# A change to a kernel

A Trainium2 kernel in raw Bass. Each change is traced through the code before it is run; then its result is given, and at the end why.

## The inputs

From the reference program:

~~~python
D_MODEL = 1024
BATCH = 1
SEQ = 1024
DEPTH = 2
DEC_BATCH = 8
DEC_SEQ = 8
PAST_LEN = 1024
PAGE_SIZE = 128
N_A_LAYERS = DEPTH // 2
N_B_LAYERS = DEPTH - N_A_LAYERS
N_HEADS = 16
HEAD_DIM = D_MODEL // N_HEADS
CONV_WIDTH = 3
D_FF = -(-8 * D_MODEL // (3 * 256)) * 256
PLE_DIM = 256
Q_BLOCK = 128
EPS = 1e-6
FORGET_BIAS_INIT = 3.0
kernel_name = "yoco_shortconv_forgetting_attn_step"
_drawn_inputs = setup_inputs
def setup_inputs(seed: int = 0) -> dict:
    key = jax.random.key(seed)
    ks = jax.random.split(key, 28)
    n_pages = PAST_LEN // PAGE_SIZE
    n_used = DEC_BATCH * n_pages
    n_pool = n_used + n_used // 4
    def nrm(k, shape, scale):
        return jax.random.normal(k, shape, jnp.float32) * scale
    return {
        'x_prompt': nrm(ks[0], (BATCH, SEQ, D_MODEL), 1.0),
        'x_sample': nrm(ks[1], (DEC_BATCH, DEC_SEQ, D_MODEL), 1.0),
        'state_conv': nrm(ks[2], (N_A_LAYERS, DEC_BATCH, CONV_WIDTH - 1, D_MODEL), 1.0),
        'cache_k': nrm(ks[3], (n_pool, PAGE_SIZE, N_HEADS, HEAD_DIM), 1.0),
        'cache_v': nrm(ks[4], (n_pool, PAGE_SIZE, N_HEADS, HEAD_DIM), 1.0),
        'cache_logf': jax.nn.log_sigmoid(FORGET_BIAS_INIT + nrm(ks[5], (n_pool, PAGE_SIZE, N_HEADS), 1.0)),
        'page_table': jax.random.permutation(ks[6], n_pool)[:n_used].reshape(DEC_BATCH, n_pages).astype(jnp.int32),
        'p_prompt': nrm(ks[7], (DEPTH, BATCH, SEQ, PLE_DIM), 1.0),
        'p_sample': nrm(ks[8], (DEPTH, DEC_BATCH, DEC_SEQ, PLE_DIM), 1.0),
        'norm_g': 1.0 + nrm(ks[9], (DEPTH, 4, D_MODEL), 0.02),
        'w_in': nrm(ks[10], (N_A_LAYERS, D_MODEL, 3 * D_MODEL), D_MODEL ** -0.5),
        'w_conv': nrm(ks[11], (N_A_LAYERS, CONV_WIDTH, D_MODEL), CONV_WIDTH ** -0.5),
        'w_out': nrm(ks[12], (N_A_LAYERS, D_MODEL, D_MODEL), D_MODEL ** -0.5),
        'g_kv': 1.0 + nrm(ks[13], (D_MODEL,), 0.02),
        'w_k': nrm(ks[14], (D_MODEL, D_MODEL), D_MODEL ** -0.5),
        'w_v': nrm(ks[15], (D_MODEL, D_MODEL), D_MODEL ** -0.5),
        'w_f': nrm(ks[16], (D_MODEL, N_HEADS), D_MODEL ** -0.5),
        'b_f': FORGET_BIAS_INIT + nrm(ks[17], (N_HEADS,), 0.1),
        'w_q': nrm(ks[18], (N_B_LAYERS, D_MODEL, D_MODEL), D_MODEL ** -0.5),
        'w_o': nrm(ks[19], (N_B_LAYERS, D_MODEL, D_MODEL), D_MODEL ** -0.5),
        'w_gate': nrm(ks[20], (DEPTH, D_MODEL, D_FF), D_MODEL ** -0.5),
        'w_up': nrm(ks[21], (DEPTH, D_MODEL, D_FF), D_MODEL ** -0.5),
        'w_down': nrm(ks[22], (DEPTH, D_FF, D_MODEL), D_FF ** -0.5),
        'w_ple': nrm(ks[23], (DEPTH, PLE_DIM, D_MODEL), PLE_DIM ** -0.5),
        'w_ple_gate': nrm(ks[24], (DEPTH, D_MODEL, D_MODEL), D_MODEL ** -0.5),
    }
def setup_inputs(seed=0):
    import zlib
    import numpy as np
    out = dict(_drawn_inputs(seed))
    spreads = {}
    factors = {'g_kv': 2.74}
    for name, (base, spread) in spreads.items():
        noise = np.random.default_rng([zlib.crc32(name.encode()), seed]).standard_normal(out[name].shape)
        drawn = base * np.exp(spread * noise) if base else spread * noise
        out[name] = __import__('jax').numpy.asarray(drawn.astype(out[name].dtype))
    for name, factor in factors.items():
        out[name] = (out[name] * factor).astype(out[name].dtype)
    return out
~~~

## The kernel

This version passes the check below. Parts that the changes do not touch are left out, as marked.

~~~python
from contextlib import ExitStack
import concourse.bass as bass
from concourse import mybir
F32 = mybir.dt.float32
F32R = mybir.dt.float32r
I32 = mybir.dt.int32
ALU = mybir.AluOpType
ACT = mybir.ActivationFunctionType
AX_X = mybir.AxisListType.X
ds = bass.ds
P = 128
D = 1024
C = D // P
SEQ = 1024
NB, NQ = 8, 8
NS = NB * NQ
T = SEQ + NS
# ... lines 18 to 24 left out
TILES = [(0, 384), (384, 384), (768, T - 768)]
NT = len(TILES)
# ... lines 27 to 31 left out
SLAB0, BLK0 = {}, {}
_s = _b = 0
for _name, _ns, _nb in STAGES:
    SLAB0[_name], BLK0[_name] = _s, _b
    _s, _b = _s + _ns, _b + _nb
SLABS, BLKS = _s, _b
# ... lines 38 to 51 stand in the diff
A_H, A_XH, A_XL, A_Y, A_G = (B0 + i * REG for i in range(5))
A_RAW = B0 + 5 * REG
A_WH = A_RAW + RAWS * 4096
A_STG = A_WH + HLS * 4096
A_RB = A_STG + 8192
A_MISC = A_RB + 4352
def trunk(nc, ins, outs):
# ... lines 59 to 65 left out
    def sb(name, shape, dt, off):
        return nc.alloc_sbuf_tensor_at(name, shape, dt, offset=off)
    h = sb("h", [P, C, T], F32, A_H)
    xs_hi = sb("xs_hi", [P, C, T], F32R, A_XH)
    xs_lo = sb("xs_lo", [P, C, T], F32R, A_XL)
    y_mix = sb("y_mix", [P, C, T], F32, A_XH)
# ... lines 72 to 74 left out
    raw = [sb(f"raw{i}", [P, 1024], F32, A_RAW + 4096 * i) for i in range(RAWS)]
    w_hi = [sb(f"w_hi{i}", [P, 1024], F32R, A_WH + 4096 * i) for i in range(HLS)]
    w_lo = [sb(f"w_lo{i}", [P, 1024], F32R, A_RAW + 4096 * i) for i in range(RAWS)]
    bgate = sb("bgate", [P, C, T], F32, A_Y)
    mix_hi = sb("mix_hi", [P, C, T], F32R, A_Y)
    zconv = sb("zconv", [P, C, T], F32, A_G)
    mix_lo = sb("mix_lo", [P, C, T], F32R, A_G)
# ... lines 82 to 86 left out
    vec_nat = sb("vec_nat", [NVEC, D], F32, A_STG + 4096)
    xn = [sb(f"xn{i}", [P, C, 384], F32, A_G + 12288 * i) for i in range(2)]
    sqp = [sb(f"sqp{i}", [P, 2, 384], F32, A_G + 24576 + 3072 * i) for i in range(2)]
    rbB = sb("rbB", [P, T], F32, A_RB)
    ssum = sb("ssum", [P, T], F32, A_STG)
# ... lines 92 to 104 stand in the diff
    off = A_MISC
    def misc(name, shape, dt=F32):
        nonlocal off
        n = 4
        for s in shape[1:]:
            n *= s
        t = sb(name, shape, dt, off)
        off += (n + 31) // 32 * 32
        assert off <= 229344
        return t
    vecT = misc("vecT", [P, C, NVEC])
# ... lines 116 to 121 stand in the diff
    ident_r = sb("ident_r", [P, P], F32R, off + 1024)
    wf_raw = misc("wf_raw", [P, C, H])
    wf_hi = misc("wf_hi", [P, C, H], F32R)
    wf_lo = misc("wf_lo", [P, C, H], F32R)
# ... lines 126 to 165 left out
    v_new = sb("v_new", [NS, D], F32, A_Y + 25696)
    sprobT = sb("sprobT", [P, NPG + 1, P], F32, A_Y + 29792)
    cum = sb("cum", [H, NK], F32, A_RAW + 4096)
# ... lines 169 to 176 stand in the diff
            return ctx.enter_context(nc.semaphore(name))
        def acc(b, t):
            return psum[:, 3 * (b % 2) + t, 0:TILES[t][1]]
        raw_landed = [sem(f"raw_landed{i}") for i in range(RAWS)]
        hi_ready = sem("hi_ready")
        lo_ready = sem("lo_ready")
        slab_used = sem("slab_used")
        acc_ready = sem("acc_ready")
        acc_free = sem("acc_free")
# ... lines 186 to 193 left out
        post_sum = sem("post_sum")
        sq_ready, sq_used = sem("sq_ready"), sem("sq_used")
# ... lines 196 to 201 stand in the diff
        conv_tr, conv_rows_done, conv_stored = sem("conv_tr"), sem("conv_rows_done"), sem("conv_stored")
        y_zero = sem("y_zero")
        sig_ready = sem("sig_ready")
        act_ready, hid_hi_ready, hid_ready = sem("act_ready"), sem("hid_hi_ready"), sem("hid_ready")
# ... lines 206 to 269 left out
        def ready(blk, t, two=False, second=0):
            return blk * NT + (2 * t + second + 1 if two else second * NT + t + 1)
# ... lines 272 to 274 left out
            return b * 21 + 10, b * 11 + 5, b * 10 + 5
        def st_mid(b, first):
# ... lines 277 to 282 stand in the diff
                return w[:, ds(c0, n)].rearrange("(k p) n -> p k n", p=P)
            def load(n, src, k, width, i=None, per=0):
                slot = n % RAWS
# ... lines 286 to 291 left out
            def plain(name, w, skip=0, take=C):
                for m in range(skip, take):
                    load(SLAB0[name] + m, cols(w, m * P), C, P)
# ... lines 295 to 301 left out
            def ffn(name, layer):
                wg, wu, wd = w_gate[layer], w_up[layer], w_down[layer]
                def gate_up(g, n, i=None):
                    for u in range(4):
                        src = (wg, wu)[u % 2]
                        load(n + u, cols(src, g * (2 * P) + (u // 2) * P), C, P, i, 12)
                def down(g, n, i=None):
                    rows = wd[ds(g * (2 * P), 2 * P), :].rearrange("(k p) n -> p k n", p=P)
                    for u in range(2):
                        load(n + u, rows[:, :, u * 512:(u + 1) * 512], 2, 512, i, 12)
                n0 = SLAB0[name]
                gate_up(0, n0)
                with sp.Fori(0, 5) as i:
                    gate_up(i * 2 + 1, n0 + 4, i)
                    down(i * 2, n0 + 8, i)
                    gate_up(i * 2 + 2, n0 + 10, i)
                    down(i * 2 + 1, n0 + 14, i)
                down(10, n0 + 64)
# ... lines 320 to 369 left out
        def _(pool):
# ... lines 371 to 373 left out
            for tb, (t0, n) in enumerate(TOKB):
                dst = x_nat[:, tb, :] if tb < 8 else xs_nat[:, :]
                src = x_prompt[0, t0:t0 + n, :] if tb < 8 else x_sample.rearrange("b t d -> (b t) d")
# ... lines 377 to 382 left out
                pool.dma_start(dst, src).then_inc(x_landed[tb], 16)
                if tb == 0:
                    pool.memset(ident[:, :], 0.0).then_inc(consts, 1)
                    pool.memset(ones[:, :], 1.0).then_inc(consts, 1)
                    pool.memset(eps_c[:, :], EPS).then_inc(consts, 1)
                    pool.wait_ge(consts, 3)
                    mask(ident[:, :], [[-1, P]], 0, 1, ALU.not_equal, 1.0)
            pool.dma_start(wf_raw[:, :, :], w_f.rearrange("(k p) n -> p k n", p=P)).then_inc(wf_landed, 16)
            pool.dma_start(bf[:, :], b_f.rearrange("(n o) -> n o", o=1)).then_inc(wf_landed, 16)
            pool.wait_ge(conv_rows_done, 2)
# ... lines 393 to 407 stand in the diff
                    pool.wait_ge(tr_dve, tr0 + tb + 1)
                    dst = prompt[t0:t0 + n, :] if tb < 8 else sample
                    r = ROWS0[tr0] + tb
                    pool.dma_start(dst, rows_out[r % 2][0:n, :]).then_inc(rows_stored[r % 2], 16)
            pool.wait_ge(acc_free, ACCS + NT * (BLK0["k"] + 8))
# ... lines 413 to 502 left out
            pool.wait_ge(pt_ready, HEADG * H)
# ... lines 504 to 510 stand in the diff
            pool.wait_ge(conv_stored, 32)
            pool.wait_ge(f_stored, 32)
        @block.scalar
        def _(act_e):
            A = nc.scalar.activation
            def hi(n, gain=None, i=None, per=0):
                out, src = w_hi[n % HLS], raw[n % RAWS]
                if i is None:
                    act_e.wait_ge(raw_landed[n % RAWS], n // RAWS * 16 + 16)
                    act_e.wait_ge(slab_used, n + 1)
                else:
                    act_e.wait_ge(raw_landed[n % RAWS], i * (per // RAWS * 16) + (n // RAWS * 16 + 16))
                    act_e.wait_ge(slab_used, i * per + (n + 1))
                if gain is None:
                    A(out[:, :], src[:, :], ACT.Copy).then_inc(hi_ready, 1)
                else:
                    for c in range(C):
                        ins = A(out[:, c * P:(c + 1) * P], src[:, c * P:(c + 1) * P], ACT.Copy,
                                scale=vecT[:, c, gain:gain + 1])
                    ins.then_inc(hi_ready, 1)
            def hi_run(n, count, gain=None):
                for j in range(n, n + count):
                    hi(j, gain)
            def block_squares(name, src, m, done, count):
                act_e.wait_ge(done, count)
                p = PQ[name]
                if m >= 3:
                    act_e.wait_ge(psq_added, 7 * p + m - 2)
                dst = SSUM[name] if m == 0 else PSQ[name][m % 2]
                A(dst[:, :], src[:, m, :], ACT.Square).then_inc(psq_ready, 1)
            def norm(name, seq, xs0, raw_split=False):
                s0, pending = STEP0[name], None
                for k, (kind, t) in enumerate(seq):
# ... lines 544 to 547 left out
                    else:
# ... lines 549 to 555 left out
                        act_e.wait_ge(sq_used, 2 + SQ0[name] + 4 * t + 4)
# ... lines 557 to 561 left out
                    if kind == "pre":
                        def pending(s=s, t=t, t0=t0, n=n):
                            act_e.wait_ge(rb_used, s + 1)
                            A(xs_hi[:, :, t0:t0 + n], xn[t % 2][:, :, 0:n], ACT.Copy).then_inc(xs_hi_ready, 1)
                    elif raw_split:
                        def pending(t=t, t0=t0, n=n):
                            act_e.wait_ge(h_ready, HR0[name] + t + 1)
# ... lines 569 to 574 stand in the diff
                    bank = 2 * (tb % 3)
                    A(h[:, 0:4, t0:t0 + n], psum[:, bank, :].rearrange("p (c t) -> p c t", c=4)[:, :, 0:n], ACT.Copy)\
                        .then_inc(tr_act, 1)
            def row(tr0, tb, bank=None):
# ... lines 579 to 581 left out
                if tr0 == TR_V and tb < 8:
                    A(v_keys[:, tb, 0:512], psum[:, bank, :], ACT.Copy).then_inc(tr_act, 1)
# ... lines 584 to 586 left out
                A(rows_out[r % 2][0:n, 0:512], psum[0:n, bank, :], ACT.Copy).then_inc(tr_act, 1)
            take_in()
            act_e.wait_ge(vec_tr, 1)
            A(vecT[:, :, :].rearrange("p c n -> p (c n)"), psum[:, 6, 0:C * NVEC], ACT.Copy).then_inc(vec_done, 1)
# ... lines 591 to 593 left out
            with act_e.Fori(0, C // 2) as i:
                for u in range(2):
                    for j in range(3):
                        hi(3 * u + j + 1, None, i, 6)
# ... lines 598 to 615 stand in the diff
                def gate_up(n, blk, chunk, par, i=None, first=False):
                    for j in range(2):
                        two = first and j == 0
# ... lines 619 to 628 stand in the diff
                                .then_inc(hid_hi_ready, 1)
                def down(n, i=None, squares=False):
                    hi(n + 1, None, i, 12)
                    if not squares:
# ... lines 633 to 793 left out
            hi_run(SLAB0["o"], 1)
            out_back(NB - 1)
# ... lines 796 to 806 stand in the diff
            for tb in range(NTB):
                row(TR_Y, tb)
        @block.vector
        def _(dve):
# ... lines 811 to 813 left out
            def lo(n, gain=None, i=None, per=0):
                part_hi, part = w_hi[n % HLS], raw[n % RAWS]
                out = w_lo[n % RAWS]
                dve.wait_ge(hi_ready, n + 1 if i is None else i * per + (n + 1))
                if gain is None:
                    V.tensor_tensor(out[:, :], part[:, :], part_hi[:, :].bitcast(F32), ALU.subtract).then_inc(lo_ready, 1)
                else:
                    for c in range(C):
                        k = slice(c * P, (c + 1) * P)
                        ins = V.scalar_tensor_tensor(out[:, k], part[:, k], vecT[:, c, gain:gain + 1],
                                                     part_hi[:, k].bitcast(F32), ALU.mult, ALU.subtract)
                    ins.then_inc(lo_ready, 1)
            def lo_run(n, count, gain=None):
                for j in range(n, n + count):
                    lo(j, gain)
            def tile_ready(blk, t, last=False, two=False, second=0):
                dve.wait_ge(acc_ready, ready(blk, t, two, second))
                if last:
                    dve.sem_inc(slab_used, 1)
# ... lines 833 to 959 left out
            def plain(name, dst, gain_next, scale=None, gain=None, squares=None, after=None, skip=0,
                      scale_of=None):
                n0, b0 = SLAB0[name], BLK0[name]
                for m in range(C):
# ... lines 964 to 969 left out
                    for t, (t0, n) in enumerate(TILES):
# ... lines 971 to 973 left out
                        if scale is None:
                            V.tensor_copy(dst[:, m, t0:t0 + n], acc(b0 + m, t)).then_inc(acc_free, 1)
                        else:
                            V.scalar_tensor_tensor(dst[:, m, t0:t0 + n], acc(b0 + m, t), scale, rbB[:, t0:t0 + n],
                                                   ALU.mult, ALU.mult).then_inc(acc_free, 1)
                    if squares and m > 1:
                        add_squares(squares, m - 1)
                    if after:
# ... lines 982 to 1010 stand in the diff
                                dve.sem_inc(acc_free, 1)
                            if t > 0:
                                t0, n = TILES[t - 1]
                                dve.wait_ge(hid_hi_ready, chunk * NT + (j * NT + t))
                                V.tensor_tensor(hid_lo[par][:, j, t0:t0 + n], act[:, t0:t0 + n],
                                                hid_hi[par][:, j, t0:t0 + n].bitcast(F32), ALU.subtract)\
                                    .then_inc(hid_ready, 1)
                def down(slab, blk, i=None, squares=None):
                    for s in range(2):
# ... lines 1020 to 1023 left out
                        if s == 0:
                            dve.wait_ge(acc_free, blk * NT + ACCS)
# ... lines 1026 to 1265 left out
            for t, (t0, n) in enumerate(TILES):
                dve.wait_ge(xs_hi_ready, XS0["o"] + t + 1)
                if t == 0:
# ... lines 1269 to 1278 stand in the diff
            for tb in range(NTB):
                row(TR_Y, tb)
        @block.tensor
        def _(pe):
            M = nc.tensor.matmul
            def three(out, wh, wl, xh, xl, first, last):
                M(out, wh, xh, start=first, stop=False)
                M(out, wh, xl, start=False, stop=False)
                return M(out, wl, xh, start=False, stop=last)
            def slab(n, i=None, per=0):
                pe.wait_ge(lo_ready, n + 1 if i is None else i * per + (n + 1))
            def weights(n, k):
                return w_hi[n % HLS][:, k], w_lo[n % RAWS][:, k]
            def tile_in_parts(blocks, xh, xl, xs0, t):
                t0, n = TILES[t]
                pe.wait_ge(xs_hi_ready, xs0 + t + 1)
                for out, sl in blocks:
                    for c in range(C):
                        wh, wl = weights(sl, slice(c * P, (c + 1) * P))
                        M(out, wh, xh[:, c, t0:t0 + n], start=c == 0, stop=False)
                        M(out, wl, xh[:, c, t0:t0 + n], start=False, stop=False)
                pe.wait_ge(xs_ready, xs0 + t + 1)
                for out, sl in blocks:
                    for c in range(C):
# ... lines 1303 to 1314 stand in the diff
                    if xs0 is not None:
                        tile_in_parts([(acc(par, t), sl)], xh, xl, xs0, t)
                    else:
                        for c in range(C):
                            wh, wl = weights(sl, slice(c * P, (c + 1) * P))
                            ins = three(acc(par, t), wh, wl, xh[:, c, t0:t0 + n], xl[:, c, t0:t0 + n],
                                        c == 0, c == C - 1)
                        ins.then_inc(acc_ready, 1)
                    if after_tile:
                        after_tile(par, t)
# ... lines 1325 to 1355 left out
            def x_in(tb, t0, n, half, c, bank):
                src = x_nat[:, tb, :] if tb < 8 else xs_nat[:, :]
# ... lines 1358 to 1370 left out
            norm("n_in", PRE)
            with pe.Fori(0, C // 2) as i:
# ... lines 1373 to 1380 stand in the diff
                        after(m)
            slab(SLAB0["out"])
            pe.wait_ge(mix_ready, C - 1)
            for t, (t0, n) in enumerate(TILES):
                pe.wait_ge(acc_free, BLK0["out"] * NT + (t + 1))
                for c in range(C - 1):
                    wh, wl = weights(SLAB0["out"], slice(c * P, (c + 1) * P))
# ... lines 1388 to 1390 left out
            for t, (t0, n) in enumerate(TILES):
                wh, wl = weights(SLAB0["out"], slice((C - 1) * P, C * P))
                three(acc(0, t), wh, wl, mix_hi[:, C - 1, t0:t0 + n], mix_lo[:, C - 1, t0:t0 + n],
                      False, True).then_inc(acc_ready, 1)
            for c in range(C):
                ins = nc.tensor.transpose(psum[0:2 + 2 * NB, 6 + c // 4, (c % 4) * P:(c % 4 + 1) * P],
# ... lines 1397 to 1414 stand in the diff
                        slab(n + s, i, 12)
                        for m in range(4):
                            for t, (t0, nn) in enumerate(TILES):
                                pe.wait_ge(acc_free, blk * NT + ((4 * s + m) * NT + t + 1))
                                for c in range(2):
                                    wh, wl = weights(n + s, slice(c * 512 + m * P, c * 512 + (m + 1) * P))
                                    ins = three(acc(m, t), wh, wl, hid_hi[par][:, c, t0:t0 + nn], hid_lo[par][:, c, t0:t0 + nn],
                                                c == 0, c == 1)
                                ins.then_inc(acc_ready, 1)
# ... lines 1424 to 1699 left out
            sequence(NB - 1, 1, False, True)
            _, na, nv = st_mid(NB - 1, False)
# ... lines 1702 to 1709 stand in the diff
            pe.wait_ge(acc_free, ACCS + NT * BLKS)
            transposes_in(TR_Y, out_of(h))
# ... lines 1712 to 1722 left out
    arrays, ins, outs = {}, [], []
# ... lines 1724 to 1732 left out
~~~

## The check

Each version is built for the chip and then run in the instruction-level simulator with its race detector on. The run must end, and the outputs must be finite and agree with the reference within bounds. A version can fail by a data race, a semaphore race, a deadlock, NaN or inf, wrong values, a read of memory that it has not written, or a refusal by the build. The simulator fills memory that was never written with NaN and refuses most reads of bytes that still belong to an earlier tile. The race detector takes semaphore waits and drains, with what follows from them, as order. Queue order serves between TensorE's matmuls and transposes, except in the row-tile case below; on another engine it does not order a compute instruction's write after an earlier compute instruction's read, whatever the distance. It also counts as data races, when nothing orders them, two engines on one PSUM bank and 32-partition quadrant, reads included; two matmuls from different row tiles of one tiling mode into one bank and quadrant; and two Pool instructions in which different Q7 cores both read or both write the same 16 partitions, the cores being counted from each operand's start partition. A wait on an engine's compute instruction covers its earlier compute instructions. Most reads of SBUF or PSUM bytes last written under another tensor's name are refused, padding included.

## Change 1, to the kernel above

~~~diff
--- before.py
+++ after.py
@@ -38,14 +38,14 @@
 RAWS = 3
 HLS = 2
 ACCS = 2 * NT
-PAIR = [("post", 0), ("post", 1), ("pre", 0), ("post", 2), ("pre", 1), ("pre", 2)]
 PRE = [("pre", 0), ("pre", 1), ("pre", 2)]
 POST = [("post", 0), ("post", 1), ("post", 2)]
-STEP0 = {"n_in": 0, "n_mix": 3, "n_ffn0": 9, "n_kv": 12, "n_att": 15, "n_ffn1": 21}
+STEP0 = {"n_in": 0, "n_ffn0": 3, "n_kv": 6, "n_ffn1": 9}
 XS0 = {"in": 0, "ffn0": 3, "pg0": 6, "kvq": 9, "o": 12, "ffn1": 15, "pg1": 18}
-SQ0 = {"n_in": 0, "n_mix": 12, "n_att": 24}
-PQ = {"n_mix": 0, "n_ffn0": 1, "n_kv": 2, "n_att": 3, "n_ffn1": 4}
-HR0 = {"n_mix": 0, "n_ffn0": 3, "n_att": 6, "n_ffn1": 9}
+SQ0 = {"n_in": 0}
+PQ = {"n_ffn0": 0, "n_kv": 1, "n_ffn1": 2}
+HR0 = {"n_ffn0": 0, "n_ffn1": 3}
+JOINT = {"out": 0, "o": 1}
 ROW_G, ROW_KV, ROW_CONV, ROW_STATE, NVEC = 0, 8, 9, 12, 28
 REG = C * T * 4
 B0 = 16640
@@ -92,13 +92,16 @@
     ssum_kv = sb("ssum_kv", [P, T], F32, A_Y)
     psq = [sb(f"psq{i}", [P, T], F32, A_XL + 4352 * i) for i in range(2)]
     psq_kv = [sb(f"psq_kv{i}", [P, T], F32, A_Y + 4352 * (1 + i)) for i in range(2)]
-    psq_att = [sb(f"psq_att{i}", [P, T], F32, A_G + 17408 + 4352 * i) for i in range(2)]
+    psq_att = [sb(f"psq_att{i}", [P, T], F32, A_G + 4352 * i) for i in range(2)]
+    hsq = [sb(f"hsq{i}", [P, 4, 384], F32, A_G + 17408 + 6144 * i) for i in range(2)]
+    hs = [sb(f"hs{i}", [P, 384], F32, A_G + 29696 + 1536 * i) for i in range(NT)]
     p_nat = sb("p_nat", [P, NTB, PLE], F32, A_G + 17408)
     pT_hi = sb("pT_hi", [P, 2, T], F32R, A_G)
     pT_lo = sb("pT_lo", [P, 2, T], F32R, A_G + 8704)
     wp_hi = sb("wp_hi", [P, 2, 1024], F32R, A_G + 17408)
     wp_lo = sb("wp_lo", [P, 2, 1024], F32R, A_G + 25600)
     hid_hi = [sb(f"hid_hi{i}", [P, 2, T], F32R, A_G + 17408 * i) for i in range(2)]
+    sig = [sb(f"sig{i}", [P, 2, T], F32, A_G + 17408 * i) for i in range(2)]
     hid_lo = [sb(f"hid_lo{i}", [P, 2, T], F32R, A_G + 17408 * i + 8704) for i in range(2)]
     act = sb("act", [P, T], F32, A_STG)
     rows_out = [sb(f"rows_out{i}", [P, D], F32, A_STG + 4096 * i) for i in range(2)]
@@ -116,6 +119,8 @@
     ident = misc("ident", [P, P])
     ones = misc("ones", [P, 1])
     eps_c = misc("eps_c", [P, 1])
+    tok_dev = misc("tok_dev", [P, 6 * NT])
+    tok_inv = misc("tok_inv", [P, 6 * NT])
     convT = misc("convT", [P, C, 2 + 2 * NB])
     causal = sb("causal", [P, P], F32, off)
     causal_r = sb("causal_r", [P, P], F32R, off + 512)
@@ -169,8 +174,8 @@
     lf_pageT = sb("lf_pageT", [H, NK], F32, A_WH + 4096)
     QW = 32
     qdiag = [sb(f"qdiag{i}", [P, C, QW], F32, A_STG + 512 + 1024 * i) for i in range(2)]
-    SSUM = {"n_mix": ssum, "n_ffn0": ssum, "n_kv": ssum_kv, "n_att": ssum, "n_ffn1": ssum}
-    PSQ = {"n_mix": psq, "n_ffn0": psq, "n_kv": psq_kv, "n_att": psq_att, "n_ffn1": psq}
+    SSUM = {"n_ffn0": ssum, "n_kv": ssum_kv, "n_ffn1": ssum}
+    PSQ = {"n_ffn0": psq, "n_kv": psq_kv, "n_ffn1": psq}
     with ExitStack() as ctx:
         psum = ctx.enter_context(nc.psum_tensor("psum", [P, 8, 512], F32))
         def sem(name):
@@ -196,6 +201,14 @@
         std_ready, rb_ready, rb_used = sem("std_ready"), sem("rb_ready"), sem("rb_used")
         h_ready = sem("h_ready")
         xs_hi_ready, xs_ready = sem("xs_hi_ready"), sem("xs_ready")
+        tile_squared, tile_summed = sem("tile_squared"), sem("tile_summed")
+        tok_sum, tok_std = sem("tok_sum"), sem("tok_std")
+        tok_ready, row_ready = sem("tok_ready"), sem("row_ready")
+        y_scaled, row_kept = sem("y_scaled"), sem("row_kept")
+        h_dve, h_pool = sem("h_dve"), sem("h_pool")
+        xs_half = sem("xs_half")
+        hsq_ready, hsq_summed = sem("hsq_ready"), sem("hsq_summed")
+        gated = sem("gated")
         conv_step = sem("conv_step")
         z_hi = sem("z_hi")
         mix_ready = sem("mix_ready")
@@ -277,6 +290,11 @@
             n, na, nv = st_before(b)
             return (n + 8, na + 4, nv + 4) if first else (n + 11, na + 6, nv + 5)
         CONV_STEPS = 14
+        def tok_blocks(t):
+            n = TILES[t][1]
+            return (0, P, n - P)
+        def tok_col(q, j=0):
+            return NT * (q % 6) + j
         @block.sync
         def _(sp):
             def cols(w, c0, n=P, k=C):
@@ -393,15 +411,45 @@
             pool.dma_start(conv_prompt[0, 0], conv_rows[0:2, :]).then_inc(conv_stored, 16)
             pool.dma_start(conv_sample[0].rearrange("b t d -> (b t) d"), conv_rows[2:2 + 2 * NB, :])\
                 .then_inc(conv_stored, 16)
-            def ffn(layer, y_free):
-                pool.wait_ge(rb_used, y_free)
+            def joint(b, y_, ffn_slab):
+                t0, n = TILES[1]
+                cols = slice(t0, t0 + n)
+                pool.wait_ge(hi_ready, ffn_slab + 2)
+                nc.gpsimd.tensor_tensor(w_lo[(ffn_slab + 1) % RAWS][:, :], raw[(ffn_slab + 1) % RAWS][:, :],
+                                        w_hi[(ffn_slab + 1) % HLS][:, :].bitcast(F32), ALU.subtract).then_inc(lo_ready, 1)
+                pool.wait_ge(lo_ready, ffn_slab + 2)
+                for half in range(2):
+                    k = slice(4 * half, 4 * half + 4)
+                    pool.wait_ge(y_scaled, 6 * b + 2 + half + 1)
+                    nc.gpsimd.tensor_tensor(h[:, k, cols], h[:, k, cols], y_[:, k, cols], ALU.add).then_inc(h_pool, 1)
+                    pool.wait_ge(h_pool, 2 * b + half + 1)
+                for t, (t0, n) in enumerate(TILES):
+                    done = 15 * b + 5 * t
+                    for half in range(2):
+                        x = hsq[half]
+                        pool.wait_ge(hsq_ready, 6 * b + 2 * t + half + 1)
+                        nc.gpsimd.tensor_tensor(x[:, 0:2, 0:n], x[:, 0:2, 0:n], x[:, 2:4, 0:n], ALU.add)\
+                            .then_inc(hsq_summed, 1)
+                        pool.wait_ge(hsq_summed, done + 2 * half + 1)
+                        if half == 0:
+                            nc.gpsimd.tensor_tensor(hs[t][:, 0:n], x[:, 0, 0:n], x[:, 1, 0:n], ALU.add)\
+                                .then_inc(hsq_summed, 1)
+                            pool.wait_ge(hsq_summed, done + 2)
+                            continue
+                        nc.gpsimd.tensor_tensor(x[:, 0, 0:n], x[:, 0, 0:n], x[:, 1, 0:n], ALU.add).then_inc(hsq_summed, 1)
+                        pool.wait_ge(hsq_summed, done + 4)
+                        nc.gpsimd.tensor_tensor(hs[t][:, 0:n], hs[t][:, 0:n], x[:, 0, 0:n], ALU.add).then_inc(hsq_summed, 1)
+                        pool.wait_ge(hsq_summed, done + 5)
+            def ffn(layer):
+                pool.wait_ge(h_dve, 4 * layer + 4)
                 pool.memset(y[:, :, :], 0.0).then_inc(y_zero, 1)
                 pool.wait_ge(acc_ready, NT * (BLK0[f"pp{layer}"] - C))
                 for tb, (t0, n) in enumerate(TOKB):
                     src = p_prompt[layer, 0, t0:t0 + n, :] if tb < 8 else \
                         p_sample[layer].rearrange("b t d -> (b t) d")
                     pool.dma_start(p_nat[0:n, tb, :], src).then_inc(p_landed, 16)
-            ffn(0, 9)
+            joint(0, y_mix, SLAB0["ffn0"])
+            ffn(0)
             def store_rows(tr0, prompt, sample):
                 for tb, (t0, n) in enumerate(TOKB):
                     pool.wait_ge(tr_act, tr0 + tb + 1)
@@ -504,7 +552,8 @@
             pool.wait_ge(v_stored, 16 * 8)
             with pool.Fori(0, NB) as b:
                 load_v(b)
-            ffn(1, 21)
+            joint(1, y, SLAB0["ffn1"])
+            ffn(1)
             store_rows(TR_Y, y_prompt[0], y_sample.rearrange("b t d -> (b t) d"))
             pool.wait_ge(rows_stored[0], 16 * (NTB + 1))
             pool.wait_ge(rows_stored[1], 16 * NTB)
@@ -569,6 +618,70 @@
                             A(xs_hi[:, :, t0:t0 + n], h[:, :, t0:t0 + n], ACT.Copy).then_inc(xs_hi_ready, 1)
                 if pending is not None:
                     pending()
+            def joint(name, y_, squares, post_row, pre_row, ffn_slab):
+                b, n0, b0 = JOINT[name], SLAB0[name], BLK0[name]
+                def take(m, t):
+                    t0, n = TILES[t]
+                    act_e.wait_ge(acc_ready, ready(b0 + m, t))
+                    if m >= 3:
+                        act_e.wait_ge(tile_summed, 21 * b + NT * (m - 3) + t + 1)
+                    dst = ssum if m == 0 else squares[m % 2]
+                    A(dst[:, t0:t0 + n], acc(b0 + m, t), ACT.Square).then_inc(tile_squared, 1)
+                    A(y_[:, m, t0:t0 + n], acc(b0 + m, t), ACT.Copy, scale=vecT[:, m, post_row:post_row + 1])\
+                        .then_inc(acc_free, 1)
+                def high(t, half):
+                    t0, n = TILES[t]
+                    if t == 1:
+                        act_e.wait_ge(h_pool, 2 * b + half + 1)
+                    else:
+                        act_e.wait_ge(h_dve, 4 * b + t + half + 1)
+                    for c in range(4 * half, 4 * half + 4):
+                        ins = A(xs_hi[:, c, t0:t0 + n], h[:, c, t0:t0 + n], ACT.Copy,
+                                scale=vecT[:, c, pre_row:pre_row + 1])
+                    ins.then_inc((xs_half, xs_hi_ready)[half], 1)
+                def h_squares(t, half):
+                    t0, n = TILES[t]
+                    if t:
+                        act_e.wait_ge(hsq_summed, 15 * b + 5 * (t - 1) + (2, 5)[half])
+                    A(hsq[half][:, :, 0:n], h[:, 4 * half:4 * half + 4, t0:t0 + n], ACT.Square).then_inc(hsq_ready, 1)
+                for m in range(C):
+                    hi(n0 + m + 1)
+                    for t in range(NT):
+                        if m < C - 1:
+                            take(m, t)
+                take(7, 0)
+                deviation(6 * b)
+                take(7, 1)
+                deviation(6 * b + 1)
+                high(0, 0)
+                take(7, 2)
+                hi(ffn_slab + 1)
+                deviation(6 * b + 2)
+                high(0, 1)
+                h_squares(0, 0)
+                h_squares(0, 1)
+                high(1, 0)
+                high(1, 1)
+                h_squares(1, 0)
+                high(2, 0)
+                high(2, 1)
+                h_squares(1, 1)
+                h_squares(2, 0)
+                deviation(6 * b + 3)
+                h_squares(2, 1)
+                keep_row(6 * b + 3)
+                hi(ffn_slab + 2)
+                deviation(6 * b + 4)
+                keep_row(6 * b + 4)
+            def deviation(q):
+                act_e.wait_ge(tok_sum, q + 1)
+                c = tok_col(q)
+                A(tok_dev[:, c:c + NT], psum[:, 6, c:c + NT], ACT.Sqrt, bias=eps_c[:, :], scale=1.0 / D)\
+                    .then_inc(tok_std, 1)
+            def keep_row(q):
+                t0, n = TILES[q % 6 - NT]
+                act_e.wait_ge(row_ready, q + 1)
+                A(rbB[:, t0:t0 + n], psum[:, 7, 0:n], ACT.Copy).then_inc(row_kept, 1)
             def take_in():
                 for tb, (t0, n) in enumerate(TOKB):
                     act_e.wait_ge(tr_ready, 2 * (TR_X + tb) + 1)
@@ -598,18 +711,12 @@
                     act_e.wait_ge(conv_step, i * (2 * CONV_STEPS) + (u + 1) * CONV_STEPS)
                     m = i * 2 + u
                     A(mix_hi[:, ds(m, 1), :], zconv[:, ds(m, 1), :], ACT.Copy).then_inc(z_hi, 1)
-            hi_run(SLAB0["out"] + 1, 1)
             for j in range(2):
                 act_e.wait_ge(conv_tr, j + 1)
                 A(conv_rows[:, 512 * j:512 * j + 512], psum[0:2 + 2 * NB, 6 + j, :], ACT.Copy)\
                     .then_inc(conv_rows_done, 1)
             act_e.wait_ge(conv_stored, 32)
-            for m in range(C):
-                if m:
-                    hi_run(SLAB0["out"] + 1 + m, 1)
-                block_squares("n_mix", y_mix, m, acc_free, ACCS + NT * (BLK0["out"] + m + 1))
-            hi_run(SLAB0["ffn0"] + 1, 1)
-            norm("n_mix", PAIR, XS0["ffn0"])
+            joint("out", y_mix, psq, ROW_G + 1, ROW_G + 2, SLAB0["ffn0"])
             def ffn(layer):
                 name = f"ffn{layer}"
                 n0, b0 = SLAB0[name], BLK0[name]
@@ -619,10 +726,17 @@
                         if not two:
                             hi(n + 2 * j + 1, None, i, 12)
                         for t, (t0, nn) in enumerate(TILES):
-                            act_e.wait_ge(acc_ready, ready(blk + 2 * j, t, two))
-                            act_e.wait_ge(hid_ready, chunk * NT + (j * NT + t + 1))
-                            A(act[:, t0:t0 + nn], acc(2 * j, t), ACT.Sigmoid).then_inc(sig_ready, 1)
-                        hi(n + 2 * j + 2, None, i, 12)
+                            if two and t == 2:
+                                deviation(6 * layer + 5)
+                                keep_row(6 * layer + 5)
+                            act_e.wait_ge(acc_free, blk * NT + (ACCS + 2 * j * NT + t + 1))
+                            A(sig[par][:, j, t0:t0 + nn], act[:, t0:t0 + nn], ACT.Sigmoid).then_inc(sig_ready, 1)
+                        if two:
+                            hi(n + 1 + 2, None, i, 12)
+                        elif not first:
+                            hi(n + 2 * j + 2, None, i, 12)
+                        else:
+                            hi(n + 2 * j + 2, None, i, 12)
                         for t, (t0, nn) in enumerate(TILES):
                             act_e.wait_ge(act_ready, chunk * NT + (j * NT + t + 1))
                             A(hid_hi[par][:, j, t0:t0 + nn], act[:, t0:t0 + nn], ACT.Copy)\
@@ -796,11 +910,7 @@
             act_e.wait_ge(so_taken, 4 * NB)
             for t, (t0, n) in enumerate(TILES):
                 A(xs_hi[:, :, t0:t0 + n], qo[:, :, t0:t0 + n], ACT.Copy).then_inc(xs_hi_ready, 1)
-            for m in range(C):
-                hi_run(SLAB0["o"] + 1 + m, 1)
-                block_squares("n_att", y, m, acc_free, ACCS + NT * (BLK0["o"] + m + 1))
-            hi_run(SLAB0["ffn1"] + 1, 1)
-            norm("n_att", PAIR, XS0["ffn1"])
+            joint("o", y, psq_att, ROW_G + 5, ROW_G + 6, SLAB0["ffn1"])
             ffn(1)
             ple(1)
             act_e.wait_ge(ple_added, 2 * C * NT)
@@ -982,29 +1092,106 @@
                         after(m)
                 if squares:
                     add_squares(squares, C - 1)
-            plain("out", y_mix, None, squares="n_mix")
-            dve.wait_ge(acc_free, ACCS + NT * (BLK0["out"] + 8))
-            lo_run(SLAB0["ffn0"] + 1, 1)
-            norm("n_mix", PAIR, y_mix, ROW_G + 1, ROW_G + 2, XS0["ffn0"])
+            def inverse_dev(q):
+                c = tok_col(q)
+                dve.wait_ge(tok_std, q + 1)
+                V.reciprocal(tok_inv[:, c:c + NT], tok_dev[:, c:c + NT]).then_inc(tok_ready, 1)
+            def joint(name, y_, squares, pre_row, xs0):
+                b, n0, b0 = JOINT[name], SLAB0[name], BLK0[name]
+                def sum_tile(m, t):
+                    t0, n = TILES[t]
+                    dve.wait_ge(tile_squared, 24 * b + NT * m + t + 1)
+                    if m >= 2:
+                        dve.wait_ge(tile_summed, 21 * b + NT * (m - 2) + t + 1)
+                    V.tensor_tensor(ssum[:, t0:t0 + n], ssum[:, t0:t0 + n], squares[m % 2][:, t0:t0 + n], ALU.add)\
+                        .then_inc(tile_summed, 1)
+                def scaled(t, half):
+                    t0, n = TILES[t]
+                    k = slice(4 * half, 4 * half + 4)
+                    dve.wait_ge(row_ready, 6 * b + t + 1)
+                    dve.wait_ge(acc_free, ACCS + ready(b0 + 7, t))
+                    rb = psum[:, 7, 0:n].rearrange("p (o n) -> p o n", o=1).broadcast_to([P, 4, n])
+                    V.tensor_tensor(y_[:, k, t0:t0 + n], y_[:, k, t0:t0 + n], rb, ALU.mult).then_inc(y_scaled, 1)
+                def added(t, half):
+                    t0, n = TILES[t]
+                    k = slice(4 * half, 4 * half + 4)
+                    dve.wait_ge(y_scaled, 6 * b + 2 * t + half + 1)
+                    V.tensor_tensor(h[:, k, t0:t0 + n], h[:, k, t0:t0 + n], y_[:, k, t0:t0 + n], ALU.add).then_inc(h_dve, 1)
+                def low(t):
+                    t0, n = TILES[t]
+                    dve.wait_ge(xs_hi_ready, xs0 + t + 1)
+                    for c in range(C):
+                        ins = V.scalar_tensor_tensor(xs_lo[:, c, t0:t0 + n], h[:, c, t0:t0 + n],
+                                                     vecT[:, c, pre_row:pre_row + 1],
+                                                     xs_hi[:, c, t0:t0 + n].bitcast(F32), ALU.mult, ALU.subtract)
+                    ins.then_inc(xs_ready, 1)
+                for m in range(C - 1):
+                    lo(n0 + m + 1)
+                    for t in range(NT):
+                        tile_ready(b0 + m, t, t == NT - 1)
+                        if m:
+                            sum_tile(m, t)
+                lo(n0 + C)
+                sum_tile(7, 0)
+                inverse_dev(6 * b)
+                sum_tile(7, 1)
+                scaled(0, 0)
+                added(0, 0)
+                inverse_dev(6 * b + 1)
+                tile_ready(b0 + 7, 2, True)
+                scaled(0, 1)
+                added(0, 1)
+                sum_tile(7, 2)
+                scaled(1, 0)
+                scaled(1, 1)
+                inverse_dev(6 * b + 2)
+                low(0)
+                scaled(2, 0)
+                scaled(2, 1)
+                added(2, 0)
+                added(2, 1)
+                low(1)
+                low(2)
+            joint("out", y_mix, psq, ROW_G + 2, XS0["ffn0"])
             def ffn(layer):
                 name = f"ffn{layer}"
                 n0, b0, c0 = SLAB0[name], BLK0[name], layer * 22
                 def gate_up(slab, blk, chunk, par, i=None, first=False):
                     for j in range(2):
                         two = first and j == 0
-                        if not two:
+                        if not two and not (first and j == 1):
                             lo(slab + 2 * j + 1, None, i, 12)
                         for t, (t0, n) in enumerate(TILES):
-                            tile_ready(blk + 2 * j, t, t == NT - 1, two)
+                            if two:
+                                if t == 1:
+                                    tile_ready(blk, 2, True, True)
+                                    lo(slab + 2)
+                                inverse_dev(6 * layer + NT + t)
+                                dve.wait_ge(row_kept, NT * layer + t + 1)
+                            tile_ready(blk + 2 * j, t, t == NT - 1 and not two, two)
+                            dve.wait_ge(hid_ready, chunk * NT + (j * NT + t + 1))
+                            V.tensor_tensor(act[:, t0:t0 + n], acc(2 * j, t), rbB[:, t0:t0 + n], ALU.mult)\
+                                .then_inc(acc_free, 1)
+                        if two:
+                            tile_ready(blk, 2, True, True, 1)
+                        for t, (t0, n) in enumerate(TILES):
                             dve.wait_ge(sig_ready, chunk * NT + (j * NT + t + 1))
-                            V.tensor_tensor(act[:, t0:t0 + n], act[:, t0:t0 + n], acc(2 * j, t), ALU.mult)\
-                                .then_inc(acc_free, 1)
-                        lo(slab + 2 * j + 2, None, i, 12)
+                            V.tensor_tensor(act[:, t0:t0 + n], act[:, t0:t0 + n], sig[par][:, j, t0:t0 + n], ALU.mult)\
+                                .then_inc(gated, 1)
+                        for t, (t0, n) in enumerate(TILES):
+                            dve.wait_ge(gated, chunk * (2 * NT) + (j * 2 * NT + t + 1))
+                            V.tensor_tensor(act[:, t0:t0 + n], act[:, t0:t0 + n], rbB[:, t0:t0 + n], ALU.mult)\
+                                .then_inc(gated, 1)
+                        if two:
+                            lo(slab + 3)
+                        else:
+                            lo(slab + 2 * j + 2, None, i, 12)
                         dve.wait_ge(acc_free, blk * NT + (ACCS + (2 * j + 1) * NT))
                         for t in range(NT + 1):
                             if t < NT:
                                 t0, n = TILES[t]
-                                tile_ready(blk + 2 * j, t, t == NT - 1, two, 1)
+                                tile_ready(blk + 2 * j + (0 if two else 1), t, t == NT - 1 and not two, two, 1 if two else 0)
+                                dve.wait_ge(gated, chunk * (2 * NT) + (j * 2 * NT + NT + t + 1))
                                 V.tensor_tensor(act[:, t0:t0 + n], act[:, t0:t0 + n], acc(2 * j + 1, t), ALU.mult)\
                                     .then_inc(act_ready, 1)
                                 dve.wait_ge(act_ready, chunk * NT + (j * NT + t + 1))
@@ -1269,10 +1456,7 @@
                     dve.wait_ge(so_taken, 4 * NB)
                 V.tensor_tensor(xs_lo[:, :, t0:t0 + n], qo[:, :, t0:t0 + n], xs_hi[:, :, t0:t0 + n].bitcast(F32),
                                 ALU.subtract).then_inc(xs_ready, 1)
-            plain("o", y, None, squares="n_att")
-            dve.wait_ge(acc_free, ACCS + NT * (BLK0["o"] + 8))
-            lo_run(SLAB0["ffn1"] + 1, 1)
-            norm("n_att", PAIR, y, ROW_G + 5, ROW_G + 6, XS0["ffn1"])
+            joint("o", y, psq_att, ROW_G + 6, XS0["ffn1"])
             ffn(1)
             ple(1)
             dve.wait_ge(ple_added, 2 * C * NT)
@@ -1303,12 +1487,6 @@
                         wh, _ = weights(sl, slice(c * P, (c + 1) * P))
                         ins = M(out, wh, xl[:, c, t0:t0 + n], start=False, stop=c == C - 1)
                     ins.then_inc(acc_ready, 1)
-            def first_two(n, blk, xh, xl, xs0):
-                slab(n)
-                slab(n + 1)
-                pe.wait_ge(acc_free, blk * NT + ACCS)
-                for t in range(NT):
-                    tile_in_parts([(acc(0, t), n), (acc(1, t), n + 1)], xh, xl, xs0, t)
             def block8(blk, par, sl, xh, xl, xs0=None, after_tile=None):
                 for t, (t0, n) in enumerate(TILES):
                     pe.wait_ge(acc_free, blk * NT + (t + 1))
@@ -1373,8 +1551,8 @@
                 for u in range(6):
                     slab(u, i, 6)
                     block8(i * 6 + u, u, u, xs_hi, xs_lo, XS0["in"])
-            def plain(name, xh, xl, xs0=None, after=None, start=0, after_tile=None):
-                for m in range(start, C):
+            def plain(name, xh, xl, xs0=None, after=None, start=0, stop=C, after_tile=None):
+                for m in range(start, stop):
                     slab(SLAB0[name] + m)
                     block8(BLK0[name] + m, m, SLAB0[name] + m, xh, xl, xs0, after_tile)
                     if after:
@@ -1397,18 +1575,105 @@
                                           convT[:, c, :], ident[:, :])
                 if c % 4 == 3:
                     ins.then_inc(conv_tr, 1)
-            plain("out", mix_hi, mix_lo, start=1)
+            def token_sums(q, src):
+                t = q % NT
+                if q:
+                    pe.wait_ge(tok_std, q)
+                for j, off in enumerate(tok_blocks(t)):
+                    c = tok_col(q, j)
+                    ins = M(psum[:, 6, c:c + 1], src[:, off:off + P], ones[:, 0:1], start=True, stop=True)
+                ins.then_inc(tok_sum, 1)
+            def post_sums(b, t):
+                pe.wait_ge(tile_summed, 21 * b + NT * 6 + t + 1)
+                token_sums(6 * b + t, ssum[:, TILES[t][0]:TILES[t][0] + TILES[t][1]])
+            def pre_sums(b, t):
+                pe.wait_ge(hsq_summed, 15 * b + 5 * t + 5)
+                token_sums(6 * b + NT + t, hs[t])
+            def token_rows(q):
+                b, k = q // 6, q % 6
+                pe.wait_ge(tok_ready, q + 1)
+                if 0 < k <= NT:
+                    pe.wait_ge(y_scaled, 6 * b + 2 * k)
+                elif q:
+                    pe.wait_ge(row_kept, NT * b + k - NT)
+                for j, off in enumerate(tok_blocks(q % NT)):
+                    c = tok_col(q, j)
+                    ins = M(psum[:, 7, off:off + P], tok_inv[:, c:c + 1].broadcast_to([P, P]), ident[:, :],
+                            start=True, stop=True)
+                ins.then_inc(row_ready, 1)
+            def last_block(name, xh, xl):
+                b, blk, n = JOINT[name], BLK0[name] + 7, SLAB0[name] + 7
+                slab(n)
+                for t, (t0, nn) in enumerate(TILES):
+                    pe.wait_ge(acc_free, blk * NT + t + 1)
+                    for c in range(C):
+                        if t and c == 4:
+                            post_sums(b, t - 1)
+                        elif t == 1 and c == 7:
+                            token_rows(6 * b)
+                        wh, wl = weights(n, slice(c * P, (c + 1) * P))
+                        ins = three(acc(blk, t), wh, wl, xh[:, c, t0:t0 + nn], xl[:, c, t0:t0 + nn], c == 0, c == C - 1)
+                    ins.then_inc(acc_ready, 1)
+            def first_pair(layer):
+                name = f"ffn{layer}"
+                n, blk, xs0, q = SLAB0[name], BLK0[name], XS0[name], 6 * layer
+                def high(u, t, half):
+                    t0, nn = TILES[t]
+                    for c in range(4 * half, 4 * half + 4):
+                        wh, wl = weights(n + u, slice(c * P, (c + 1) * P))
+                        M(acc(blk + u, t), wh, xs_hi[:, c, t0:t0 + nn], start=c == 0, stop=False)
+                        M(acc(blk + u, t), wl, xs_hi[:, c, t0:t0 + nn], start=False, stop=False)
+                def low(u, t):
+                    t0, nn = TILES[t]
+                    for c in range(C):
+                        wh, _ = weights(n + u, slice(c * P, (c + 1) * P))
+                        ins = M(acc(blk + u, t), wh, xs_lo[:, c, t0:t0 + nn], start=False, stop=c == C - 1)
+                    ins.then_inc(acc_ready, 1)
+                slab(n)
+                for t in range(NT):
+                    pe.wait_ge(acc_free, blk * NT + t + 1)
+                    pe.wait_ge(xs_half, NT * layer + t + 1)
+                    high(0, t, 0)
+                    if t == 0:
+                        token_rows(q + 1)
+                        post_sums(layer, 2)
+                    pe.wait_ge(xs_hi_ready, xs0 + t + 1)
+                    high(0, t, 1)
+                    if t == 0:
+                        token_rows(q + 2)
+                        slab(n + 1)
+                    elif t == 2:
+                        token_rows(q + 3)
+                        pe.wait_ge(xs_ready, xs0 + t + 1)
+                        low(0, t)
+                    pe.wait_ge(acc_free, (blk + 1) * NT + t + 1)
+                    high(1, t, 0)
+                    high(1, t, 1)
+                    if t == 2:
+                        pre_sums(layer, 1)
+                    else:
+                        pe.wait_ge(xs_ready, xs0 + t + 1)
+                        low(0, t)
+                    low(1, t)
+                    if t == 1:
+                        pre_sums(layer, 0)
+                token_rows(q + 4)
+            plain("out", mix_hi, mix_lo, start=1, stop=C - 1)
             pe.wait_ge(conv_rows_done, 2)
-            norm("n_mix", PAIR)
+            last_block("out", mix_hi, mix_lo)
             def ffn(layer):
                 name = f"ffn{layer}"
                 n0, b0, c0 = SLAB0[name], BLK0[name], layer * 22
+                def last_row(par, t):
+                    if t == 0:
+                        pre_sums(layer, 2)
+                        token_rows(6 * layer + 5)
                 def gate_up(n, blk, i=None, first=False):
                     if first:
-                        first_two(n, blk, xs_hi, xs_lo, XS0[name])
+                        first_pair(layer)
                     for u in range(2 if first else 0, 4):
                         slab(n + u, i, 12)
-                        block8(blk + u, u, n + u, xs_hi, xs_lo)
+                        block8(blk + u, u, n + u, xs_hi, xs_lo, None, last_row if first and u == 2 else None)
                 def down(n, blk, chunks, par, i=None):
                     pe.wait_ge(hid_ready, chunks * NT + NT)
                     for s in range(2):
@@ -1702,8 +1967,8 @@
             sample_probs(NB - 1, na, nv)
             sample_pv(NB - 1, na, nv)
             out_back(NB - 1)
-            plain("o", xs_hi, xs_lo, XS0["o"])
-            norm("n_att", PAIR)
+            plain("o", xs_hi, xs_lo, XS0["o"], stop=C - 1)
+            last_block("o", xs_hi, xs_lo)
             ffn(1)
             ple(1)
             pe.wait_ge(ple_added, 2 * C * NT)
~~~

### Trace

1. Hunks in order.
- Constants: PAIR is dropped; STEP0, SQ0, PQ and HR0 are renumbered; JOINT is added.
- Buffers: psq_att moves to A_G. hsq (A_G+17408), hs (A_G+29696) and sig (on hid_hi's bytes) are added, plus tok_dev and tok_inv.
- Semaphores: tile_squared, tile_summed, tok_*, row_*, y_scaled, h_dve, h_pool, xs_half, hsq_* and gated.
- Helpers: tok_blocks, tok_col.
- Pool: joint (lo_ready, h tile 1, hsq sums), and ffn now waits on h_dve.
- ACT: joint, deviation, keep_row; ffn gate_up takes the sigmoid from `act` into `sig`.
- DVE: joint, and gate_up rescales by rbB.
- PE: token_sums (bank 6), token_rows (bank 7), last_block, first_pair, last_row.

2. Space. T = 1088 and REG = 34816. hsq ends at 17408+12288 = 29696, and hs ends at 29696+4608 = 34304, inside REG. tok_dev and tok_inv add 72 bytes each, rounded to 96. The growth is small, and `assert off <= 229344` guards part of it.

3. tok_blocks. For n=384 the offsets are 0, 128, 256; for n=320 they are 0, 128, 192. The last tile rewrites row columns 192..255 with the same values, each with start=True. Could the second start=True damage the first block? It clears bits, not data, and nothing accumulates there. Bank 6 columns stay below 18.

4. Bank 6. ACT reads it in deviation(q) after `tok_sum >= q+1`; PE's next write waits `tok_std >= q+1`. The conv transposes that used banks 6 and 7 are covered by `pe.wait_ge(conv_rows_done, 2)`. Bank 7: k=1,2,3 wait y_scaled 2,4,6, after DVE's scaled() reads of tiles 0,1,2. k=4,5 wait row_kept 1,2. No same-bank pair is left unordered.

5. ssum and psq in "out". take(3,t) waits tile_summed t+1, which is sum_tile(1,t), the last reader of squares[1]. sum_tile(2,t) waits t+1 for its ssum input. low(0) writes xs_lo over psq[1] columns 0:384; it waits xs_hi_ready, set by high(0,1), after h_dve 2, after sum_tile(7,0). For low(2) the same chain passes h_dve 4. That overlap is ordered.

6. y_mix and xs_hi share bytes. high(0,half) waits h_dve half+1, high(2,half) waits 3+half, high(1,half) waits h_pool. Each follows the addition that reads the same tile and half. last_block("o") still reads xs_hi tiles 1 and 2 while high(0,0) writes only tile 0, whose matmuls take(7,0) has waited for.

7. acc_free. take(7,t) brings the count to 6+3*b0+22+t. first_pair's second block needs 3*(b0+9)+t+1 = 3*b0+28+t, which is equal.

8. Pool's lo_ready. Could it be counted before DVE's lo(n0+8)? Pool waits hi_ready ffn_slab+2, from hi(ffn_slab+1), which waits slab_used ffn_slab+2. DVE gives that in tile_ready(b0+7,2,True), after added(0,0) waited on y_scaled, which covers the earlier lo. DVE's next lo(slab+2) follows acc_ready blk*3+5, which needed Pool's slab. That closes it.

9. The start of ffn, looking for a cycle. PE token_rows(q+3) needs inverse_dev(3), which needs deviation(3) and pre_sums(0), all earlier. keep_row(3) sets row_kept 1. DVE at t=1 passes tile_ready (slab_used for slab n) and then lo(n+2), fed by ACT's hi(ffn_slab+2). Deviation(4) and keep_row(4) follow. At t=2 the last row needs PE block u=2 tile 0, whose slab n+2 is ready and whose acc_free is one gate consumption. No cycle appears.

10. sig shares hid_hi's bytes. For one j and tile, ACT writes sig, DVE reads it (`gated`), and ACT later writes hid_hi after act_ready. Chunk 2's sig follows acc_ready of matmuls queued behind down(0), so PE has finished hid_hi[0].

11. Slab counts in the first gate_up on ACT, with n = SLAB0["ffn0"]. The joint issues hi up to n, then hi(n+1) and hi(n+2); hi_ready is n+3. At j=0, two is true: the leading hi is skipped, and after the sigmoids `hi(n + 1 + 2, None, i, 12)` issues slab n+3; hi_ready is n+4. At j=1, two is false, so the unchanged lines `if not two:` / `hi(n + 2 * j + 1, None, i, 12)` issue hi(n+3) again. After the j=1 sigmoids the else branch issues hi(n+4). Does DVE match? DVE has `if not two and not (first and j == 1)`, so it does lo(n+3) once, at the end of j=0. ACT has no such exclusion. Slab n+3 is therefore split twice on ACT.

12. What the second hi(n+3) does. It waits `raw_landed` and `slab_used >= n+4`, both met since the first one. It reads raw[(n+3)%3] and writes w_hi[(n+3)%2]. Who last wrote those raw bytes? DVE's `lo(slab + 3)` wrote w_lo[(n+3)%3], at the same address A_RAW+4096*i under another name. Could ACT come first? Its preceding hid_hi copies wait act_ready, incremented by DVE's up multiply after lo(slab+3). So the w_lo write is always earlier. Could slab n+6 have reloaded the slot? The load's waits are left out, but n+3 is not yet used: slab_used for it comes only with DVE's j=1 up tiles, whose product needs the j=1 sigmoids, after this ACT instruction. The read always finds bytes last written as w_lo.

13. Further effects. PE's block u=3 reads w_hi[(n+3)%2], and the second hi writes that slot without waiting for those reads, a data race. The data written would be the high part of the low half, hence wrong. hi_ready also runs one ahead: lo(n+4) waits n+5, which the duplicate meets before hi(n+4) has run.

14. Ranking. All of these stem from the repeated hi(n+3). The illegal read of raw under w_lo's bytes is the input of that instruction, precedes its write to w_hi, and occurs on every schedule. The PE/ACT race on w_hi is the close second. The forecast is a refused read in the first FFN pair.

Verdict before the run: it reads memory that it has not written, or goes out of bounds (chance of passing: 3 in 100).

### Result

The version failed with a data race.

~~~text
RaceCondition: Single-core race (core 0)
WRITE(w_hi1_60) without proper synchronization with prior op READ(w_hi1_60) which is PE instruction #2670, but this WRITE is only synchronized with PE instructions through #2620.
Prior Instruction I-11321 :  PE Matmult out=[dt.float32@psum_set+1536:[[4096, 128], [1, 384]]] in=[dt.float32r@xs_lo_51_set:[[8704, 128], [1, 384]], dt.float32r@w_hi1_60_set:[[1024, 128], [1, 128]]] start_tensor_calc=False stop_tensor_calc=False tile_size=(128, 128) tile_position=(0, 0) 
Current Instruction I-2867 : ACT Activation wait:S[slab_used]>=36 out=[dt.float32r@w_hi1_60_set:[[1024, 128], [1, 1024]]] in=[dt.float32@raw2_58_set:[[1024, 128], [1, 1024]], 0, 1, 0] func=ActivationFunctionType.Copy  update:S[hi_ready]++1
~~~

## Trying a fix

Step 13, from step 11's repeated `hi(n + 3)`: 36 is `n + 4`, so slab 35 in `raw2` and `w_hi1`. PE #2670 reads `xs_lo` into bank 3: block `u=3`, tile 0. The write's waits reach PE only through #2620, likely `token_rows(6 * layer + 5)`.

~~~diff
--- before.py
+++ after.py
@@ -724,5 +724,5 @@
                     for j in range(2):
                         two = first and j == 0
-                        if not two:
+                        if not two and not (first and j == 1):
                             hi(n + 2 * j + 1, None, i, 12)
                         for t, (t0, nn) in enumerate(TILES):
~~~

ACT now splits slab `n + 3` once, matching DVE's exclusion, so `w_hi1` stays intact for block `u=3` and `hi_ready` is `n + 4` before `hi(n + 4)`. Later groups keep both splits. No buffer or wait is added. The remaining risk is a fault hidden later, in the shared `sig` bytes, the second joint or renumbered norms whose lines are partly left out; the printed counts close, so a pass is likelier. Chance of passing: 77 in 100.

The patched version passed the check.

The pass confirms that the duplicate split was the fault and that, in this check, no further one stood behind it. The patch cures it with no added wait and gives up no overlap; it was not run on a chip. Both layers call the same `gate_up`, and DVE already had this exclusion, so no other printed place needs mending. The slab number rests on the left-out `STAGES`, though the 24 `in` and 8 `out` slabs printed support it.

## Why change 1 failed

A count wait orders only what came before that count. `slab_used >= n + 1` frees a slot for one write; a repeat finds the wait already met, while PE may be reading the new weights. Before the change, `j=0` ended on `n+2` and `j=1` began with `n+3`, so each slab was split once. On a chip the repeat would take low parts as input, and the Trainium skill's architecture overview calls unsynced concurrent access a real hazard.

The trace in hindsight. Steps 11 to 13 reached the cause. Step 14 went wrong in its ranking: it put the read of `raw` under `w_lo`'s bytes first, as "the input of that instruction". Step 6 has a false detail that does not touch its conclusion: ACT runs `take(7, 1)` before `high(0, 0)`, so `last_block` has finished tile 1 by then and at most tile 2 is still being read.

That a refusal of the input would be reported before the output's race was assumed. Nothing printed gives that order, and the message reports the write. The stale-name read of step 12 does follow from the address that `w_lo` and `raw` share, but no message confirms it. One instruction carried both faults, so the choice between the two kinds of failure needed more doubt.

Step 13's early `hi_ready` count also follows from the code, though no run reported it. The patched version has none of the three, since all came from the extra call.

To carry over. When a prefetch of a shared slot is moved one iteration earlier on two engines, list each engine's slab indices for the special first trip and check that each index occurs exactly once. A repeated threshold wait such as `slab_used >= n + 1` does not protect a second write.
